# A change to a kernel

A Trainium2 kernel in raw Bass. Each change is traced through the code before it is run; then its result is given, and at the end why.

## The inputs

From the reference program:

~~~python
D_MODEL = 1024
BATCH = 1
SEQ = 512
DEPTH = 1
MIX_WIDTH = D_MODEL
SSM_WIDTH = MIX_WIDTH // 2
ATTN_WIDTH = MIX_WIDTH - SSM_WIDTH
SSM_GROUP = 16
SSM_GROUPS = SSM_WIDTH // SSM_GROUP
SSM_STATE = 64
HEAD_DIM = 64
N_HEADS = ATTN_WIDTH // HEAD_DIM
IDX_HEADS = 8
IDX_DIM = 64
TOPK_MAX = 256
QBLOCK = 32
NUM_BUCKETS = 32
MAX_DISTANCE = 128
EPS = 1e-6
DT_MIN = 1e-3
DT_MAX = 1e-1
SPLITS = (SSM_WIDTH, SSM_WIDTH, ATTN_WIDTH, ATTN_WIDTH, ATTN_WIDTH, ATTN_WIDTH,
          IDX_HEADS * IDX_DIM, IDX_DIM, IDX_HEADS)
IN_WIDTH = 2 * SSM_WIDTH + 4 * ATTN_WIDTH + IDX_HEADS * IDX_DIM + IDX_DIM + IDX_HEADS
POOL_WINDOWS = (2, 4, 8, 16)
N_POOL_GROUPS = len(POOL_WINDOWS)
POOL_GROUP = D_MODEL // 8
POOL_WIDTH = POOL_GROUP * N_POOL_GROUPS
N_HEADS_2 = D_MODEL // HEAD_DIM
N_KV_GROUPS = 2
HEADS_PER_GROUP = N_HEADS_2 // N_KV_GROUPS
ATTN_WIDTH_2 = N_HEADS_2 * HEAD_DIM
N_NSA_BRANCHES = 3
KV_WIDTH = N_NSA_BRANCHES * 2 * N_KV_GROUPS * HEAD_DIM
CMP_BLOCK = 32
def setup_inputs(seed=0):
    out = dict(first_inputs(seed))
    for name, value in second_inputs(seed + 1).items():
        if name != "x":
            out[name + "_2"] = value
    return out
def setup_inputs(seed=0):
    import zlib
    import numpy as np
    out = dict(_drawn_inputs(seed))
    spreads = {}
    factors = {'rel_bias': 4.714,
     'norm_g': 7.694,
     'b_ada': 8.0,
     'q_gain': 8.0,
     'k_gain': 8.0,
     'a_re': 64.0,
     'a_im': 64.0,
     'log_dt': 64.0,
     'b_re': 64.0,
     'b_im': 64.0,
     'c_re': 64.0,
     'c_im': 64.0,
     'w_glu': 3.007,
     'b_glu': 64.0,
     'q_norm_w_2': 38.002,
     'k_norm_w_2': 42.723,
     'cmp_b1_2': 64.0,
     'conv_b_2': 33.856,
     'attn_norm_w_2': 4.286,
     'pool_scale_2': 8.0,
     'cmp_pos_2': 5.92,
     'cmp_w1_2': 3.41,
     'ffn_norm_w_2': 8.0}
    for name, (base, spread) in spreads.items():
        noise = np.random.default_rng([zlib.crc32(name.encode()), seed]).standard_normal(out[name].shape)
        drawn = base * np.exp(spread * noise) if base else spread * noise
        out[name] = __import__('jax').numpy.asarray(drawn.astype(out[name].dtype))
    for name, factor in factors.items():
        out[name] = (out[name] * factor).astype(out[name].dtype)
    return out
~~~

## The kernel

This version passes the check below. Parts that the changes do not touch are left out, as marked.

~~~python
import math
from contextlib import ExitStack
import numpy as np
import concourse.bass as bass
from concourse import mybir
S = 512
D = 1024
KT = D // 128
TT = S // 128
NEG = -1.0e30
TAKEN = -3.0e38
EPS = 1e-6
# ... lines 13 to 20 left out
DFF = 2752
FT = -(-DFF // 128)
SQ2PI = math.sqrt(2.0 / math.pi)
def program(nc, x, c, rel_bias, norm_g, w_ada, b_ada, w_in, q_gain, k_gain, a_re, a_im, log_dt,
# ... lines 25 to 34 left out
    with ctx:
        def sem(name):
            return ctx.enter_context(nc.semaphore(name))
        ARENA = 53200
        arena = ctx.enter_context(nc.sbuf_tensor("arena", [128, ARENA], f32))
        bank = [ctx.enter_context(nc.psum_tensor(f"bank{i}", [128, 512], f32)) for i in range(8)]
        class Zone:
            def __init__(self, at, end=ARENA):
                self.at, self.end = at, end
            def take(self, words, *shape):
                a = arena[:, self.at:self.at + words]
                self.at += words
                assert self.at <= self.end, (self.at, self.end)
                if len(shape) > 1:
                    names = "abcd"[:len(shape)]
                    a = a.rearrange(f"p ({' '.join(names)}) -> p {' '.join(names)}",
                                    **{n: s for n, s in zip(names, shape)})
                return a
# ... lines 53 to 55 left out
        xrow = z.take(4096, TT, D)
# ... lines 57 to 151 left out
        OB0 = z.at
        oT2 = z.take(4096, 8, S)
        mg = z.take(4096, TT, D)
        cvw = z.take(2 * 88, 2, 4, FT)
        cvr = z.take(2 * 128, 2, 128)
        pTc = z.take(2048, TT, 512)
        w3 = arena[:, OB0 - 5120:OB0 - 1024].rearrange("p (k n) -> p k n", k=KT)
        xn2 = arena[:, OB0:OB0 + 4096].rearrange("p (a b) -> p a b", a=TT)
        kcT = arena[:, OB0 - 4096:OB0 - 4096 + 3072].rearrange("p (a g n) -> p a g n", a=2, g=3)
        kvr = arena[:, OB0:OB0 + 2048].rearrange("p (a b) -> p a b", a=TT)
        kdup = arena[:, OB0 + 2048:OB0 + 4096].rearrange("p (a b) -> p a b", a=TT)
        q2b = arena[:, OB0 + 4096:OB0 + 6144].rearrange("p (a b) -> p a b", a=TT)
        kcd = arena[:, OB0 + 6144:OB0 + 8192].rearrange("p (a b) -> p a b", a=TT)
        mT = hT
        z = Zone(BASE)
        aT = z.take(FT * 512, FT, S)
        fc = z.take(4 * 512, 2, 2, 512)
        ft = z.take(2 * 512, 2, 512)
        upS = z.take(2 * 2 * 512, 2, 2, 512)
# ... lines 171 to 177 stand in the diff
        uses = [0] * 8
        def name_proj(*names):
            for n in names:
                b = len(PROJ) % 4
                PROJ[n], PBANK[n], PUSE[n] = len(PROJ), b, uses[b]
                uses[b] += 1
        def name_aux(*names, banks=None):
            for n in names:
                b = 4 + len(AUX) % 4 if banks is None else banks
                AUX[n], ABANK[n], AUSE[n] = len(AUX), b, uses[b]
                uses[b] += 1
        def name_fill(*names, banks=7):
            for n in names:
                FILL[n], FBANK[n], FUSE[n] = len(FILL), banks, uses[banks]
                uses[banks] += 1
        def four(name):
            return [(name, t) for t in range(TT)]
# ... lines 195 to 198 left out
        name_aux("ccol", "lam", "cols", *[("x", k) for k in range(KT)], "c1", "c2", "bt0", "bt1",
                 "rb", "rb2", ("mod", 0), ("mod", 1), ("mod", 2), ("mod", 3), "cols2")
        name_proj(*four("u"), "ki", *four("qi"), *four("k"), *four("v"), *four("q"), *four("z"), *four("az"))
        name_aux(*ssm_names(0), "wi", ("v", 0), *rel_names(0), *rel_names(1), *rel_names(2), ("y", 0), *ssm_names(1),
                 *rel_names(3), ("v", 1), ("y", 1), *ssm_names(2), ("v", 2), *four("kt"), ("y", 2),
                 *ssm_names(3), ("v", 3), *four("qt"), ("y", 3))
# ... lines 205 to 245 left out
        FILL_TILES = four("yp1") + four("m10") + four("m11")
# ... lines 247 to 254 left out
        name_proj(*four("ya0"), *four("ya1"))
# ... lines 256 to 259 left out
        UP_ORDER = [FT - 2, FT - 1] + list(range(FT - 2))
        UP_AT = {j: n for n, j in enumerate(UP_ORDER)}
        NG = FT - 2
# ... lines 263 to 266 left out
        for j in UP_ORDER[:2]:
            for a in range(2):
                TAP[a, j] = len(TAP)
        for J in range(NG // 2 + 1):
            for a in (1, 0):
# ... lines 272 to 279 stand in the diff
            return bank[PBANK[name]]
        def abank(name):
            return bank[ABANK[name]]
        def fbank(name):
            return bank[FBANK[name]]
        def proj_ready(eng, name):
            eng.wait_ge(proj_done, PROJ[name] + 1)
        def aux_ready(eng, name):
            eng.wait_ge(aux_done, AUX[name] + 1)
# ... lines 289 to 302 left out
        def cols_of(w, k0, k1, c0, c1):
            return w[0, k0 * 128:k1 * 128, c0:c1].rearrange("(k p) n -> p k n", p=128)
# ... lines 305 to 307 left out
        def chunk(name, last, kt, n, parts):
            CHUNKS.append((name, last, kt, n, parts))
# ... lines 310 to 319 left out
        for j in range(2):
            chunk(("out", j), ("proj", (f"out{j}", 3)), KT, 512,
                  [(0, 512, lambda j=j: cols_of(w_out, 0, KT, 512 * j, 512 * j + 512))])
        def wchunk(name, last, w, kt, c0, n=512):
            chunk(name, ("proj", last), kt, n, [(0, n, lambda: cols_of(w, 0, kt, c0, c0 + n))])
# ... lines 325 to 328 left out
        chunk("c1", ("aux", ("hid", 1)), 32, 128,
# ... lines 330 to 333 left out
        chunk("yp1", ("fill", ("yp1", 3)), 4, 512, [(0, 512, lambda: cols_of(w_pool_br_2, 0, 4, 512, 1024))])
        for name, c0 in (("m10", OFF_MG + 1024), ("m11", OFF_MG + 1536)):
            chunk(name, ("fill", (name, 3)), KT, 512,
                  [(0, 512, lambda c0=c0: cols_of(w_in_2, 0, KT, c0, c0 + 512))])
# ... lines 338 to 340 left out
        wchunk("wo1", ("wo1", 3), w_o_2, KT, 512)
        for J in (FT // 2 - 1, *range(FT // 2 - 1)):
            n = 256 if J < FT // 2 - 1 else 192
            chunk(("f", J), ("proj", ("fv", FT - 1)) if J == FT // 2 - 1 else ("product", 14 * J + 14), KT, 512,
                  [(0, n, lambda J=J, n=n: cols_of(w_up_2, 0, KT, 256 * J, 256 * J + n)),
# ... lines 346 to 364 stand in the diff
            eng.wait_ge(slot_full[s], full)
            return slot_view(s, kt, n)
        u_dram = nc.dram_tensor("u_dram", (G, GC, L, NCH), f32).ap()
        y_dram = nc.dram_tensor("y_dram", (G, GC, L, NCH), f32).ap()
        rb_one_dram = nc.dram_tensor("rb_one_dram", (8, 640), f32).ap()
# ... lines 370 to 435 left out
        y_skip = sem("y_skip")
        y_tanh = sem("y_tanh")
        z_done = sem("z_done")
        ys_done = sem("ys_done")
# ... lines 440 to 446 stand in the diff
        cvw_done = sem("cvw_done")
        kc_zero = sem("kc_zero")
        pooled_done = sem("pooled_done")
        kgain_done = sem("kgain_done")
# ... lines 451 to 468 left out
        x2_done = sem("x2_done")
        tap_done = sem("tap_done")
        hsum_done = sem("hsum_done")
        wsum_done = sem("wsum_done")
# ... lines 473 to 478 stand in the diff
        x3_done = sem("x3_done")
        out_done = sem("out_done")
        class Steps:
            def __init__(self, eng, s):
# ... lines 483 to 500 left out
        def _(sp_):
# ... lines 502 to 511 left out
            for t in range(TT):
                sp_.dma_start(xrow[:, t, :], x[0, 128 * t:128 * t + 128, :]).then_inc(x_in[t], 16)
            ada_load(0)
            ada_load(1)
            for a, src in enumerate((b_re, b_im)):
                for half in range(2):
                    sp_.dma_start(braw[a][0:32, 1024 * half:1024 * half + 1024],
                                  src[0].rearrange("g p i -> g (p i)")).then_inc(b_in, 16)
            for a, src in enumerate((c_re, c_im, c_re)):
                sp_.dma_start(craw[:, :, a, :], src[0].rearrange("(m g) o p -> (g o) m p", g=8)).then_inc(craw_in, 16)
# ... lines 522 to 527 left out
            sp_.dma_start(wki, cols_of(w_in, 0, KT, 3584, 3656)).then_inc(wki_in, 16)
# ... lines 529 to 553 left out
            for n, (name, last, kt, cols, parts) in enumerate(CHUNKS):
# ... lines 555 to 580 left out
                    ssm_swap(3)
                if name == ("gate", 0):
                    ssm_back(3)
                if name == "kv2":
                    aux_ready(sp_, ("pv", NS1 - 1))
# ... lines 586 to 593 stand in the diff
                        sp_.wait_ge(aux_done, AUX[res] + 1)
                    elif kind == "fill":
                        fill_ready(sp_, res)
                    else:
                        sp_.wait_ge(proj_done, PROJ[res] + 1)
                w = slot_view(n % 2, kt, cols)
                for c0, c1, src in parts:
# ... lines 601 to 617 stand in the diff
            seen = [0, 0]
            def begin_aux(name):
                assert AUX[name] == seen[0], (name, AUX[name], seen)
                seen[0] += 1
                if AUSE[name]:
                    pe.wait_ge(bank_free[ABANK[name]], AUSE[name])
                return bank[ABANK[name]]
            def begin_proj(name):
# ... lines 626 to 629 left out
                return bank[PBANK[name]]
            def one_rows(name, t, chunk_name, act, n=512):
                w = weights(pe, chunk_name)
                kt = w.shape[1]
                ps = begin_proj((name, t))
# ... lines 635 to 637 left out
                mm.then_inc(proj_done, 1)
            def one_cols(name, j, chunk_name, act):
                w = weights(pe, chunk_name)
                kt = w.shape[1]
                ps = begin_proj((name, j))
# ... lines 643 to 645 left out
                mm.then_inc(proj_done, 1)
# ... lines 647 to 652 left out
            def turn(name, blocks, eye=None):
# ... lines 654 to 659 left out
                mm.then_inc(aux_done, 1)
# ... lines 661 to 672 left out
            def u_step(s):
                pe.wait_ge(wu_in[s], 16)
                w = slot_view(0, KT, 512)
                for k in range(4 * s, 4 * s + 4):
# ... lines 677 to 680 left out
                    for j in range(4):
# ... lines 682 to 684 left out
                        if k == KT - 1:
                            mm.then_inc(proj_done, 1)
            def mod_turn(s):
# ... lines 688 to 692 left out
                mm.then_inc(aux_done, 1)
# ... lines 694 to 697 left out
            for a in range(2):
# ... lines 699 to 701 left out
                mm.then_inc(aux_done, 1)
# ... lines 703 to 705 left out
            for name, c0, n in (("rb", 0, 512), ("rb2", 512, 128)):
                pe.matmul(begin_aux(name)[0:8, 0:n], rb_in[0:33, :], onehot[0:33, c0:c0 + n],
                          start=True, stop=True).then_inc(aux_done, 1)
# ... lines 709 to 717 left out
            def ssm_taps(q):
# ... lines 719 to 721 left out
                for a in range(2):
# ... lines 723 to 727 left out
                    mm.then_inc(aux_done, 1)
# ... lines 729 to 735 left out
            def ssm_chunks(q):
# ... lines 737 to 743 left out
                mm.then_inc(aux_done, 1)
            def ssm_out(q):
# ... lines 746 to 754 left out
                mm.then_inc(aux_done, 1)
            def rels(hp):
                for i in range(1, TT):
                    n = 128 * (i + 1)
                    for h in (2 * hp, 2 * hp + 1):
                        r = 64 * (h % 2)
                        pe.matmul(begin_aux(("rel", i, h))[:, 0:n], qiT[r:r + 64, hp, 128 * i:128 * i + 128],
                                  kiT[r:r + 64, 0:n], start=True, stop=True).then_inc(aux_done, 1)
# ... lines 763 to 766 left out
            mm.then_inc(proj_done, 1)
# ... lines 768 to 830 left out
            def pair_values(n):
# ... lines 832 to 835 left out
                for m in range(i + 1):
                    for e in range(2):
                        mm = pe.matmul(ps[64 * e:64 * e + 64, 0:128], v1[:, m, 128 * p + 64 * e:128 * p + 64 * e + 64],
                                       pT[:, n % 2, e, 128 * m:128 * m + 128], start=(m == 0), stop=(m == i),
                                       skip_group_check=True)
                mm.then_inc(aux_done, 1)
            def pair_fill(n):
                for key, k in FILL1_MM[2 * n:2 * n + 2]:
                    kind, j = key
# ... lines 845 to 852 left out
                    s_, _, kt, cols = CH[key if kind == "gate" else "glu"]
# ... lines 854 to 878 left out
            for t in range(TT):
                for j in range(2):
# ... lines 881 to 886 left out
                    mm.then_inc(proj_done, 1)
# ... lines 888 to 890 left out
            for t in range(TT):
# ... lines 892 to 897 left out
                mm.then_inc(proj_done, 1)
# ... lines 899 to 922 left out
            for a in range(2):
# ... lines 924 to 928 left out
                mm.then_inc(aux_done, 1)
# ... lines 930 to 944 left out
            mm.then_inc(aux_done, 1)
# ... lines 946 to 950 left out
            mm.then_inc(aux_done, 1)
# ... lines 952 to 955 left out
            for j in range(4):
                pe.matmul(begin_proj(("ypm", j))[:, :], pwS[:, j, :], plT[:, j, :], start=True, stop=True)\
                    .then_inc(proj_done, 1)
# ... lines 959 to 969 left out
            for i in range(TT + 1):
                if i < TT:
                    for odd in range(2):
# ... lines 973 to 978 left out
                        mm.then_inc(aux_done, 1)
# ... lines 980 to 998 left out
            def sub_values(n):
# ... lines 1000 to 1002 left out
                if b == 0:
                    pe.wait_ge(bank_free[ABANK[key]], AUSE[key])
                    pe.matmul(ps[:, 0:128], vbd[:, g, 128 * (p % 2):128 * (p % 2) + 128],
                              pTc[:, i, 128 * (p // 2):128 * (p // 2) + 128], start=True, stop=False,
                              skip_group_check=True)
# ... lines 1008 to 1016 left out
                else:
                    assert AUX[key] == seen[0], (key, seen)
                    seen[0] += 1
                    mm.then_inc(aux_done, 1)
            def sub_fill(n):
                for m in range(FILL_TO[n - 1] if n else 0, FILL_TO[n]):
# ... lines 1023 to 1027 left out
                    s_, _, kt, cols = CH[key[0]]
# ... lines 1029 to 1093 left out
            for a, key in enumerate(("fg", "fv")):
                up_part(a, key, FT - 2, slice(384, 512)).then_inc(proj_done, 1)
            for a, key in enumerate(("fg", "fv")):
                begin_proj((key, FT - 1))
                up_part(a, key, FT - 1, slice(0, 512)).then_inc(proj_done, 1)
            def up_group(g):
                J, a = g // 2, g % 2
                b0, c0 = 4 * (1 - g % 2), 256 * a
                w = weights(pe, ("f", J))
                A = [[w[:, 4 * n:4 * n + 4, c0 + 128 * m:c0 + 128 * m + 128] for n in range(2)] for m in range(2)]
                B = [[hT[:, 4 * n:4 * n + 4, 256 * m:256 * m + 256] for m in range(2)] for n in range(2)]
                def product(b, left, right, first):
                    ps = bank[b0 + b][:, 0:256]
                    for k in range(4):
                        mm = pe.matmul(ps, left[:, k, :], right[:, k, :], start=(first and k == 0), stop=(k == 3),
                                       skip_group_check=True)
# ... lines 1110 to 1113 left out
                else:
                    pe.wait_ge(block_done, 4 * (g - 2) + 4)
# ... lines 1116 to 1121 left out
                pe.wait_ge(pcopy_done, 4 * g + 1)
                product(0, wS[:, a, 1], hS[:, 1], False)
                pe.wait_ge(pcopy_done, 4 * g + 2)
                product(1, wS[:, a, 3], B[1][1], False)
                pe.wait_ge(pcopy_done, 4 * g + 3)
# ... lines 1127 to 1150 stand in the diff
            for a, src in ((0, a_re), (1, a_im)):
                for half in range(2):
                    act.dma_start(lraw[0:32, a, 64 * half:64 * half + 64], src[0]).then_inc(lam_in, 16)
            for at, n, src in ROWS:
                act.dma_start(colr[at:at + n, :], src).then_inc(rows_in, 16)
            aux_ready(act, "ccol")
            act.activation(silc[:, 8:16], abank("ccol")[:, 0:8], ACT.Tanh, scale=0.5).then_inc(act_tanhc, 1)
            aux_ready(act, "lam")
            act.activation(sp[:, 2:4, :], abank("lam")[:, 0:64].rearrange("p (a b) -> p a b", a=2), ACT.Copy)\
               .then_inc(afree("lam"), 1)
            for t in range(TT):
# ... lines 1162 to 1164 left out
                act.activation(sqx, xrow[:, t, :], ACT.Square, accum_out=stat[:, t:t + 1]).then_inc(sq_done, 1)
            for t in range(TT):
                act.wait_ge(root_done, t + 1)
                act.activation(xrow[:, t, :], xrow[:, t, :], ACT.Copy, scale=stat[:, t:t + 1]).then_inc(xn_done, 1)
            def h_even(k):
                act.wait_ge(mod_done, k // 4 + 1)
                act.activation(hT[:, k, :], hT[:, k, :], ACT.Identity, scale=modc[:, 8 + k:9 + k],
                               bias=modc[:, k:k + 1]).then_inc(ha_ready, 1)
            for k in range(KT):
                aux_ready(act, ("x", k))
                act.activation(hT[:, k, :], abank(("x", k))[:, :], ACT.Copy).then_inc(afree(("x", k)), 1)
# ... lines 1176 to 1186 left out
            for name, c0, n in (("rb", 0, 512), ("rb2", 512, 128)):
                aux_ready(act, name)
                act.activation(rb_row[0:8, c0:c0 + n], abank(name)[0:8, 0:n], ACT.Copy).then_inc(afree(name), 1)
            h_even(0)
            h_even(2)
            for at, n, src in ROWS2:
                act.dma_start(colr[at:at + n, :], src).then_inc(rows2_in, 16)
            for at, src in GCOLS:
                for half in range(2):
                    act.dma_start(colr[at:at + 1, 64 * half:64 * half + 64], src).then_inc(rows2_in, 16)
# ... lines 1197 to 1203 left out
            def ssm_taps(q):
                for a in range(2):
# ... lines 1206 to 1210 left out
                    act.activation(Kx[0:GC, 4 * a:4 * a + 4, 112:240],
                                   abank(("k", q, a))[0:GC, :].rearrange("p (a b) -> p a b", a=4),
                                   ACT.Copy).then_inc(afree(("k", q, a)), 1)
            def ssm_inputs(q):
                for a in range(2):
                    aux_ready(act, ("z", q, a))
                    act.activation(Wn[:, 4 * a:4 * a + 4, :],
                                   abank(("z", q, a))[:, :].rearrange("p (a b) -> p a b", a=4),
                                   ACT.Copy).then_inc(afree(("z", q, a)), 1)
# ... lines 1220 to 1222 left out
            def ssm_chunks(q):
                aux_ready(act, ("v", q))
                if q:
                    act.wait_ge(aux_done, AUX[("y", q - 1)] + 1)
                act.activation(Vb, abank(("v", q))[:, :].rearrange("p (a b) -> p a b", a=QG),
                               ACT.Copy).then_inc(afree(("v", q)), 1)
            def ssm_out(q):
# ... lines 1230 to 1232 left out
                act.activation(Yq[q], abank(("y", q))[:, :].rearrange("p (a b) -> p a b", a=QG),
                               ACT.Copy).then_inc(afree(("y", q)), 1)
            for j in range(4):
                proj_ready(act, ("u", j))
                act.activation(u[:, j, :].rearrange("p (s c) -> p s c", s=L),
                               pbank(("u", j))[:, :].rearrange("p (c s) -> p s c", s=L),
                               ACT.Copy).then_inc(pfree(("u", j)), 1)
            def qi_in(j):
                proj_ready(act, ("qi", j))
                act.activation(qiT[:, j, :], pbank(("qi", j))[:, :], ACT.Copy).then_inc(pfree(("qi", j)), 1)
# ... lines 1243 to 1245 left out
            act.activation(wiT, pbank("ki")[64:72, :], ACT.Copy).then_inc(pfree("ki"), 1)
# ... lines 1247 to 1256 left out
            def az_in(t):
                proj_ready(act, ("az", t))
                act.activation(az[:, t, :], pbank(("az", t))[:, :], ACT.Tanh, scale=0.5).then_inc(az_tanh, 1)
            def z_in(j):
                proj_ready(act, ("z", j))
                act.activation(sz[:, j, :].rearrange("p (s c) -> p s c", s=L),
                               pbank(("z", j))[:, :].rearrange("p (c s) -> p s c", s=L),
                               ACT.Tanh, scale=0.5).then_inc(sz_tanh, 1)
# ... lines 1265 to 1274 left out
            def gelu_tanh(j):
                act.wait_ge(y_skip, j + 1)
                act.activation(gt[:, j % 2, :], gt[:, j % 2, :], ACT.Tanh, scale=SQ2PI * 0.044715).then_inc(y_tanh, 1)
# ... lines 1278 to 1280 left out
            act.activation(wi, abank("wi")[:, 0:32].rearrange("p (a b) -> p a b", a=TT), ACT.Copy,
                           scale=8 ** -0.5).then_inc(afree("wi"), 1)
# ... lines 1283 to 1332 left out
            def pair_exp(n):
                i, p = SUB1[n]
                for e in range(2):
                    act.wait_ge(lg_done, 2 * n + e + 1)
                    buf = pr[:, n % 3, e, 0:128 * (i + 1)]
                    c0, c1 = 16 + 2 * (n % 2) + e, 40 + 2 * (n % 4) + e
                    act.activation(buf, buf, ACT.Exp, scale=-1.0, bias=sml[:, c0:c0 + 1],
                                   accum_out=sml[:, c1:c1 + 1]).then_inc(exp_done, 1)
            def pair_turned(n):
# ... lines 1342 to 1344 left out
                for e in range(2):
                    aux_ready(act, ("pt", n, e))
                    act.activation(pT[:, n % 2, e, 0:128 * (i + 1)], abank(("pt", n, e))[:, 0:128 * (i + 1)],
                                   ACT.Copy).then_inc(afree(("pt", n, e)), 1)
# ... lines 1349 to 1361 left out
            def many_columns_in(key, dst, ms, src=None):
                for m in ms:
                    aux_ready(act, (key, m))
                    act.activation(dst[:, m, :], abank((key, m))[:, :], ACT.Copy).then_inc(afree((key, m)), 1)
# ... lines 1366 to 1383 left out
            def up_in(j):
                proj_ready(act, ("up", j))
                act.activation(upT[:, j, :], pbank(("up", j))[:, :], ACT.Copy).then_inc(pfree(("up", j)), 1)
# ... lines 1387 to 1412 left out
            act.activation(kcmp[:, :, 0:NCMP], abank("kcm")[:, 0:64].rearrange("p (a b) -> p a b", a=2)[:, :, 0:NCMP],
                           ACT.Copy).then_inc(afree("kcm"), 1)
            tanh_rows("m00", mg, 0, (2, 3))
            for j in range(4):
                proj_ready(act, ("ypm", j))
                act.activation(ypT[:, j, :], pbank(("ypm", j))[:, :], ACT.Copy,
                               scale=colv[:, CV_PS + j:CV_PS + j + 1]).then_inc(pfree(("ypm", j)), 1)
# ... lines 1420 to 1429 left out
            def sub_exp(n):
                i, p, b = SUB2[n]
                for e in range(2):
                    act.wait_ge(lg2_done, 2 * n + e + 1)
                    buf = pr2[:, n % 3, e, 0:128 * (i + 1)]
                    c0, c1 = 16 + 2 * (n % 2) + e, 40 + 2 * (n % 4) + e
                    act.activation(buf, buf, ACT.Exp, scale=-1.0, bias=sml[:, c0:c0 + 1],
                                   accum_out=sml[:, c1:c1 + 1]).then_inc(exp2_done, 1)
            def sub_turned(n):
# ... lines 1439 to 1443 left out
                for e in range(2):
                    aux_ready(act, ("pt2", n, e))
                    act.activation(pT2[:, n % 2, e, 0:128 * (i + 1)], abank(("pt2", n, e))[:, 0:128 * (i + 1)],
                                   ACT.Copy).then_inc(afree(("pt2", n, e)), 1)
            for n in range(NS2 + 2):
# ... lines 1449 to 1452 left out
                if n < NS2:
                    for key, t in fill_ends(n):
                        if key != "yp1":
                            fill_ready(act, (key, t))
                            act.activation({"m10": row2, "m11": plT}[key][:, t, :], fbank((key, t))[:, :], ACT.Tanh,
                                           scale=0.5).then_inc(ffree((key, t)), 1)
# ... lines 1459 to 1464 left out
            def up_bias(a, j, src):
                m = src.shape[0]
                n = UP_AT[j]
                if a == 0 and n >= 2:
                    act.wait_ge(act_done, n - 1)
                act.activation(fc[0:m, n % 2, a, :], src, ACT.Identity,
                               scale=cvw[0:m, a, 2, j:j + 1], bias=cvw[0:m, a, 3, j:j + 1]).then_inc(tap_done, 1)
            def up_tanh(j, m=128):
                n = UP_AT[j]
                act.wait_ge(gatec_done, n + 1)
                act.activation(ft[0:m, n % 2, :], fc[0:m, n % 2, 0, :], ACT.Tanh, scale=0.5).then_inc(ftanh_done, 1)
            def up_copies(g):
                b0 = 4 * (1 - g % 2)
                for c, (b, n) in enumerate(((0, 1), (1, 2), (2, 3), (0, 5))):
                    act.wait_ge(product_done, 7 * g + n)
                    act.activation(upP[:, g % 2, c, :], bank[b0 + b][:, 0:256], ACT.Copy).then_inc(pcopy_done, 1)
            act.wait_ge(cvw_done, 2)
            for j, m in ((FT - 2, 128), (FT - 1, 64)):
                for a, key in enumerate(("fg", "fv")):
# ... lines 1484 to 1486 left out
            for J in range(NG // 2 + 1):
                if J:
                    for h in range(2):
                        act.wait_ge(block_done, 4 * (2 * J - 1) + 2 * h + 2)
                        up_bias(1, 2 * J - 2 + h, upS[:, 1, h, :])
                if J < NG // 2:
                    up_copies(2 * J)
                    for h in range(2):
                        act.wait_ge(block_done, 4 * (2 * J) + 2 * h + 2)
                        up_bias(0, 2 * J + h, upS[:, 0, h, :])
# ... lines 1497 to 1502 stand in the diff
            pool.dma_start(onehot[0:33, :], k_bucket).then_inc(onehot_in, 16)
            pool.dma_start(rb_in[0:32, :], rel_bias).then_inc(rb_in_s, 16)
            pool.memset(rb_in[32:33, :], 1.0).then_inc(rb_one, 1)
            pool.wait_ge(rb_one, 1)
# ... lines 1507 to 1515 left out
            def x_roots():
                for t in range(TT):
                    root(slice(t, t + 1))
# ... lines 1519 to 1522 left out
            def consts_load():
# ... lines 1524 to 1528 left out
                for a, src in enumerate(GAINS):
                    pool.dma_start(gains[:, 128 + 64 * a:192 + 64 * a], src.partition_broadcast(128)).then_inc(gains_in, 16)
            for q in range(NQ):
# ... lines 1532 to 1589 left out
                pool.tensor_tensor(Vb, Vb, w2, ALU.subtract).then_inc(s_done, 1)
# ... lines 1591 to 1593 left out
            pool.dma_start(xrow[:, 0:2, :], x_rows[:, 0:2, :]).then_inc(x_again[0], 16)
# ... lines 1595 to 1606 left out
            pool.dma_start(xrow[:, 2:4, :], x_rows[:, 2:4, :]).then_inc(x_again[1], 16)
# ... lines 1608 to 1611 left out
            for a in range(2):
                for tap in range(4):
                    src = conv_w_2[0, tap] if tap < 3 else conv_b_2[0]
                    src = src[DFF * a:DFF * a + DFF]
                    r0 = FT * tap
# ... lines 1617 to 1620 left out
            def pool_mix():
                for j in range(4):
                    proj_out(pool, ("up", j))
                for j, w in enumerate((2, 4, 8, 16)):
                    src, m, flip = upT[:, j, :], 1, 0
                    while m < w:
# ... lines 1627 to 1629 left out
                        src, m, flip = dst, 2 * m, 1 - flip
# ... lines 1631 to 1633 left out
                    pool.tensor_tensor(p_, p_, upT[:, j, :], ALU.subtract).then_inc(pooled_done, 1)
            def rope(x_, cos, sin, shape):
# ... lines 1636 to 1639 left out
                lo = x_[:, :, 0:32] if len(shape) == 3 else x_[:, :, :, 0:32]
                hi = x_[:, :, 32:64] if len(shape) == 3 else x_[:, :, :, 32:64]
# ... lines 1642 to 1672 left out
        def _(v):
# ... lines 1674 to 1698 left out
            def t_(n):
# ... lines 1700 to 1878 left out
            def head_norm(name, gain, done, buf, heads=8, sq=score[:, 0, :]):
# ... lines 1880 to 1886 left out
                for t in range(TT):
# ... lines 1888 to 1893 left out
                    ins.then_inc(done, 1)
# ... lines 1895 to 1955 left out
            def fill1(kind, j):
                if kind == "gate":
                    v.wait_ge(badr_in, 16)
                    fill_ready(v, (kind, j))
                    v.tensor_tensor(gate_b[:, 512 * j:512 * j + 512], fbank((kind, j))[:, :],
                                    badr[:, 512 * j:512 * j + 512], ALU.add).then_inc(ffree((kind, j)), 1)
# ... lines 1962 to 1968 left out
            v.wait_ge(aux_done, AUX[("y", 3)] + 1)
# ... lines 1970 to 1985 left out
            def pair_normed(n):
                i, p = SUB1[n]
                cols, c0, c1 = 128 * (i + 1), 28 + 2 * (n % 2), 40 + 2 * (n % 4)
# ... lines 1989 to 2010 left out
            def row_scaled_one(dst, t):
                v.wait_ge(root_done, roots[0])
                v.tensor_scalar(dst[:, t, :], xrow[:, t, :], stat[:, t:t + 1], None, ALU.mult).then_inc(xn_done, 1)
# ... lines 2014 to 2102 left out
            def compressed_scores(i):
                if i >= 2:
                    v.wait_ge(aux_done, AUX[("cp", i - 2)] + 1)
# ... lines 2106 to 2146 left out
            def sub_normed(n):
                i, p, b = SUB2[n]
                cols, c0, c1 = 128 * (i + 1), 28 + 2 * (n % 2), 40 + 2 * (n % 4)
# ... lines 2150 to 2156 left out
            def sub_out(u):
                i, p, b = SUB2[2 * u]
                aux_ready(v, ("pv2", u))
                v.tensor_copy(oT2[:, p, 128 * i:128 * i + 128], abank(("pv2", u))[:, 0:128])\
# ... lines 2161 to 2180 left out
                    v.scalar_tensor_tensor(buf[:, t, :], buf[:, t, :], 1.0, pbank((f"ya{j}", t))[:, :], ALU.add, ALU.mult)\
                        .then_inc(pfree((f"ya{j}", t)), 1)
                    proj_out(v, (f"ya{j}", t))
                    d = mg[:, t, 512 * j:512 * j + 512]
                    v.tensor_tensor(d, d, buf[:, t, :], ALU.add).then_inc(mg_done, 1)
# ... lines 2186 to 2195 stand in the diff
                v.sem_inc(pfree((f"{name}{j}", t)), 1)
            def x2_square(t):
                half_added("wo", t, 1, x2_done)
                row_square(t, aT[:, 8:10, :].rearrange("p a b -> p (a b)"))
            n_added = [0]
            half_added("wo", 0, 0, x2_done)
            half_added("wo", 1, 0, x2_done)
# ... lines 2203 to 2206 left out
            half_added("wo", 2, 0, x2_done)
# ... lines 2208 to 2211 left out
            half_added("wo", 3, 0, x2_done)
# ... lines 2213 to 2216 left out
            B11, B21 = hT[:, 0:4, 0:256], hT[:, 4:8, 0:256]
            B12, B22 = hT[:, 0:4, 256:512], hT[:, 4:8, 256:512]
# ... lines 2219 to 2224 left out
            v.tensor_tensor(hS[:, 3], B21, hS[:, 1], ALU.subtract).then_inc(hsum_done, 1)
            def weight_sums(g):
                J, a = g // 2, g % 2
# ... lines 2228 to 2230 left out
                A11, A12 = w[:, 0:4, c0:c0 + 128], w[:, 4:8, c0:c0 + 128]
                A21, A22 = w[:, 0:4, c0 + 128:c0 + 256], w[:, 4:8, c0 + 128:c0 + 256]
# ... lines 2233 to 2235 left out
                v.tensor_tensor(wS[:, a, 3], A12, wS[:, a, 1], ALU.subtract).then_inc(wsum_done, 1)
            def up_blocks(g):
                a, b0 = g % 2, 4 * (1 - g % 2)
                p35, p74, p2 = [bank[b0 + b][:, 0:256] for b in range(1, 4)]
                u2 = upP[:, a, 3, :]
# ... lines 2241 to 2243 left out
                v.tensor_tensor(upS[:, a, 0, 0:256], p2, upP[:, a, 0, :], ALU.add).then_inc(block_done, 1)
                v.wait_ge(pcopy_done, 4 * g + 4)
                v.wait_ge(product_done, 7 * g + 6)
                v.tensor_tensor(upS[:, a, 0, 256:512], u2, p35, ALU.add).then_inc(block_done, 1)
                v.tensor_tensor(upS[:, a, 1, 256:512], u2, upP[:, a, 2, :], ALU.add).then_inc(block_done, 1)
                v.wait_ge(product_done, 7 * g + 7)
                v.tensor_tensor(upS[:, a, 1, 0:256], u2, p74, ALU.add).then_inc(block_done, 1)
            def up_taps(a, j, src, m=128):
# ... lines 2252 to 2254 left out
                step(v.scalar_tensor_tensor(f_[:, 1:S], src[:, 0:S - 1], cvw[0:m, a, 1, j:j + 1], f_[:, 1:S],
                                            ALU.mult, ALU.add))
                step(v.scalar_tensor_tensor(f_[:, 2:S], src[:, 0:S - 2], cvw[0:m, a, 0, j:j + 1], f_[:, 2:S],
                                            ALU.mult, ALU.add))
                if a == 0:
                    v.sem_inc(gatec_done, 1)
            def up_act(j, m=128):
                n = UP_AT[j]
                v.wait_ge(ftanh_done, n + 1)
# ... lines 2264 to 2269 stand in the diff
                    up_taps(a, j, pbank((key, j))[0:m, :], m)
                    v.sem_inc(pfree((key, j)), 1)
                up_act(j, m)
            for J in range(NG // 2 + 1):
                if J < NG // 2:
                    weight_sums(2 * J + 1)
                if J:
                    for h in range(2):
                        up_taps(1, 2 * J - 2 + h, upS[:, 1, h, :])
                        up_act(2 * J - 2 + h)
                if J < NG // 2:
                    up_blocks(2 * J)
                    if J < NG // 2 - 1:
# ... lines 2283 to 2293 stand in the diff
        "w_pool_br_2", "w_attn_br_2", "w_o_2", "ffn_norm_w_2", "w_up_2", "conv_w_2", "conv_b_2", "w_down_2"]
def shape_constants():
    f = np.float32
    ident = np.eye(128, dtype=f)
    bucket = np.zeros((33, 640), f)
# ... lines 2299 to 2317 left out
    for i, w in enumerate((2, 4, 8, 16)):
# ... lines 2319 to 2335 left out
~~~

## The check

Each version is built for the chip and then run in the instruction-level simulator with its race detector on. The run must end, and the outputs must be finite and agree with the reference within bounds. A version can fail by a data race, a semaphore race, a deadlock, NaN or inf, wrong values, a read of memory that it has not written, or a refusal by the build. The simulator fills memory that was never written with NaN and refuses most reads of bytes that still belong to an earlier tile.

## Change 1, to the kernel above

~~~diff
--- before.py
+++ after.py
@@ -171,7 +171,14 @@
         upP = z.take(2 * 4 * 256, 2, 4, 256)
         wS = z.take(2 * 4 * 512, 2, 4, 4, 128)
         hS = z.take(4 * 1024, 4, 4, 256)
+        dS = z.take(2 * 4 * 256, 2, 4, 256)
+        dT = z.take(2 * 4 * 256, 2, 4, 256)
+        z = Zone(OB0 + 8192 + 512)
+        dP = z.take(2 * 4 * 256, 2, 4, 256)
         xn3 = arena[:, BASE:BASE + 4096].rearrange("p (a b) -> p a b", a=TT)
+        def down_acc(i, name):
+            n = ("P1", "P5", "P7", "P6", "P2", "P3", "P4", "R").index(name)
+            return bank[4 * (1 - i) + n // 2][:, 256 * (n % 2):256 * (n % 2) + 256]
         PROJ, AUX, FILL = {}, {}, {}
         PBANK, ABANK, FBANK = {}, {}, {}
         PUSE, AUSE, FUSE = {}, {}, {}
@@ -272,8 +279,7 @@
                 for j in ((2 * J - 2, 2 * J - 1) if a else (2 * J, 2 * J + 1)):
                     if 0 <= j < NG:
                         TAP[a, j] = len(TAP)
-        name_aux(*four("dn0"))
-        name_proj(*four("dn1"))
+        NP = 10
         proj_done, aux_done, fill_done = sem("proj_done"), sem("aux_done"), sem("fill_done")
         bank_free = [sem(f"bank_free{b}") for b in range(8)]
         def pbank(name):
@@ -346,19 +352,14 @@
                    (256, 256 + n, lambda J=J, n=n: cols_of(w_up_2, 0, KT, DFF + 256 * J, DFF + 256 * J + n))])
         for a in range(2):
             for b in range(3):
-                last = ("used", 1 + 2 * a + b) if b < 2 else (("aux", "proj")[a], (f"dn{a}", 3))
-                if b < 2:
-                    parts = [(0, 512, lambda a=a, b=b: cols_of(w_down_2, 8 * b, 8 * b + 8, 512 * a, 512 * a + 512))]
-                else:
-                    parts = [("down", a, None)]
-                chunk(("d", a, b), last, 8 if b < 2 else 6, 512, parts)
+                chunk(("d", a, b), ("pair", NP * a + (4, 8, 10)[b]), 8 if b < 2 else 6, 512, [("down", a, b)])
         slot_full = [sem("slot0_full"), sem("slot1_full")]
         CH, count = {}, [0, 0]
         for n, (name, last, kt, cols, parts) in enumerate(CHUNKS):
             if name == "u":
                 CH[name] = (0, 0, kt, cols)
                 continue
-            count[n % 2] += 16 * (2 if parts[0][0] == "down" else len(parts))
+            count[n % 2] += 16 * ((2, 2, 4)[parts[0][2]] if parts[0][0] == "down" else len(parts))
             CH[name] = (n % 2, count[n % 2], kt, cols)
         def weights(eng, name):
             s, full, kt, n = CH[name]
@@ -440,7 +441,6 @@
         kv1_in = sem("kv1_in")
         x_again = [sem(f"x_again{a}") for a in range(2)]
         x1_done = sem("x1_done")
-        chunk_used = sem("chunk_used")
         small_in = sem("small_in")
         pw_in = sem("pw_in")
         conv_in = sem("conv_in")
@@ -473,6 +473,11 @@
         product_done = sem("product_done")
         pcopy_done = sem("pcopy_done")
         block_done = sem("block_done")
+        dsum_done = sem("dsum_done")
+        dpair_done = sem("dpair_done")
+        dlast_done = sem("dlast_done")
+        dcopy_done = sem("dcopy_done")
+        du_done = sem("du_done")
         gatec_done = sem("gatec_done")
         ftanh_done = sem("ftanh_done")
         act_done = sem("act_done")
@@ -586,8 +591,8 @@
                     sp_.dma_start(w3, cols_of(w_in_2, 0, KT, OFF_KV, OFF_KV + 512)).then_inc(kv1_in, 16)
                 if n >= 2:
                     kind, res = CHUNKS[n - 2][1]
-                    if kind == "used":
-                        sp_.wait_ge(chunk_used, res)
+                    if kind == "pair":
+                        sp_.wait_ge(dpair_done, res)
                     elif kind == "product":
                         sp_.wait_ge(product_done, res)
                     elif kind == "aux":
@@ -601,17 +606,26 @@
                     if c0 is None:
                         sp_.dma_start(w[c1, :, :], src()).then_inc(slot_full[n % 2], 16)
                     elif c0 == "down":
-                        wd = w_down_2[0, 2048:DFF, 512 * c1:512 * c1 + 512]
-                        sp_.dma_start(w[:, 0:5, :], wd[0:640, :].rearrange("(k p) n -> p k n", p=128))\
-                           .then_inc(slot_full[n % 2], 16)
-                        sp_.dma_start(w[0:64, 5, :], wd[640:704, :]).then_inc(slot_full[n % 2], 16)
+                        a, b = c1, src
+                        nk = 4 if b < 2 else 2
+                        for h in range(2):
+                            r0 = 128 * (NP * h + 4 * b)
+                            sp_.dma_start(w[:, nk * h:nk * h + nk, :],
+                                          w_down_2[0, r0:r0 + 128 * nk, 512 * a:512 * a + 512]
+                                          .rearrange("(k p) n -> p k n", p=128)).then_inc(slot_full[n % 2], 16)
+                        if b == 2:
+                            for k, r0, m in ((4, 2560, 128), (5, 2688, 64)):
+                                sp_.dma_start(w[0:m, k, :], w_down_2[0, r0:r0 + m, 512 * a:512 * a + 512])\
+                                   .then_inc(slot_full[n % 2], 16)
                     else:
                         sp_.dma_start(w[:, :, c0:c1], src()).then_inc(slot_full[n % 2], 16)
-            for n in range(8):
-                a, t = n // 4, n % 4
-                sp_.wait_ge(x3_done, n + 1)
-                sp_.dma_start(out[0, 128 * t:128 * t + 128, 512 * a:512 * a + 512],
-                              xrow[:, t, 512 * a:512 * a + 512]).then_inc(out_done, 16)
+            for a in range(2):
+                for i in range(2):
+                    for h in range(2):
+                        t = i + 2 * h
+                        sp_.wait_ge(x3_done, 4 * (2 * a + i) + 2 * h + 2)
+                        sp_.dma_start(out[0, 128 * t:128 * t + 128, 512 * a:512 * a + 512],
+                                      xrow[:, t, 512 * a:512 * a + 512]).then_inc(out_done, 16)
             sp_.wait_ge(out_done, 128)
         @block.tensor
         def _(pe):
@@ -1127,24 +1141,63 @@
                 product(2, A[1][1], hS[:, 3], False)
             for g in range(NG):
                 up_group(g)
-            pe.wait_ge(block_done, 4 * (NG - 2) + 4)
+            def down_product(a, i, name, left, right, first, last):
+                mm = pe.matmul(down_acc(i, name), left, right, start=first, stop=last, skip_group_check=True)
+                if (i, name) == (1, "P4"):
+                    mm.then_inc(dpair_done, 1)
+                elif last:
+                    mm.then_inc(dlast_done, 1)
+            def down_pair(a, p):
+                n, b = NP * a + p, p // 4
+                nk = 4 if b < 2 else 2
+                if a == 0:
+                    pe.wait_ge(act_done, p + NP + 3)
+                w = weights(pe, ("d", a, b))
+                kp, kq = p - 4 * b, nk + p - 4 * b
+                first, last = p == 0, p == NP - 1
+                pe.wait_ge(dsum_done, n + 1)
+                for i in range(2):
+                    if first and a == 0:
+                        pe.wait_ge(block_done, 4 * (NG - 2 + i) + 4)
+                    lo, hi = slice(128 * i, 128 * i + 128), slice(256 + 128 * i, 384 + 128 * i)
+                    A11, A12, A22 = aT[:, p, lo], aT[:, p + NP, lo], aT[:, p + NP, hi]
+                    s_ = [dS[:, n % 2, m, lo] for m in range(4)]
+                    t_ = [dT[:, n % 2, m, :] for m in range(4)]
+                    B11, B21, B22 = w[:, kp, 0:256], w[:, kq, 0:256], w[:, kq, 256:512]
+                    if first and a:
+                        pe.wait_ge(dcopy_done, 3 * i + 3)
+                    down_product(a, i, "P1", A11, B11, first, last)
+                    down_product(a, i, "P5", s_[0], t_[0], first, last)
+                    down_product(a, i, "P7", s_[2], t_[2], first, last)
+                    if first and a:
+                        pe.wait_ge(du_done, i + 1)
+                    down_product(a, i, "P6", s_[1], t_[1], first, last)
+                    if first and a:
+                        pe.wait_ge(x3_done, 4 * i + 1)
+                    down_product(a, i, "P2", A12, B21, first, last)
+                    if first and a:
+                        pe.wait_ge(x3_done, 4 * i + 2)
+                    down_product(a, i, "P3", s_[3], B22, first, last)
+                    if first and a:
+                        pe.wait_ge(x3_done, 4 * i + 4)
+                    down_product(a, i, "P4", A22, t_[3], first, last)
+            def down_rest(a):
+                if a == 0:
+                    pe.wait_ge(act_done, 2)
+                w = weights(pe, ("d", a, 2))
+                for i in range(2):
+                    for k, m in ((FT - 2, 128), (FT - 1, 64)):
+                        for h, names in enumerate((("P2", "P3"), ("P4", "R"))):
+                            left = aT[0:m, k, 256 * h + 128 * i:256 * h + 128 * i + 128]
+                            for c, name in enumerate(names):
+                                pe.matmul(down_acc(i, name), left, w[0:m, k - FT + 6, 256 * c:256 * c + 256],
+                                          start=(name == "R" and m == 128), stop=(name == "R" and m == 64),
+                                          skip_group_check=True)
             for a in range(2):
-                if a:
-                    pe.wait_ge(block_done, 4 * NG)
-                banks = [(begin_aux, begin_proj)[a]((f"dn{a}", t)) for t in range(TT)]
-                for b in range(3):
-                    w = weights(pe, ("d", a, b))
-                    if a == 0:
-                        pe.wait_ge(act_done, min(8 * b + 10, FT))
-                    for t in range(TT):
-                        for k in range(8 * b, min(8 * b + 8, FT)):
-                            m = 128 if k < FT - 1 else 64
-                            mm = pe.matmul(banks[t][:, :], aT[0:m, k, 128 * t:128 * t + 128], w[0:m, k - 8 * b, :],
-                                           start=(k == 0), stop=(k == FT - 1))
-                        if b == 2:
-                            mm.then_inc((aux_done, proj_done)[a], 1)
-                    if b < 2:
-                        mm.then_inc(chunk_used, 1)
+                for p in range(NP):
+                    if p == 8:
+                        down_rest(a)
+                    down_pair(a, p)
         @block.scalar
         def _(act):
             step = Steps(act, act_step)
@@ -1497,6 +1550,13 @@
                     up_copies(2 * J + 1)
                     for h in range(2):
                         up_tanh(2 * J + h)
+            for a in range(2):
+                for i in range(2):
+                    if a:
+                        act.wait_ge(x3_done, 4 * i + 4)
+                    for n, name in enumerate(("P1", "P5", "P7")):
+                        act.wait_ge(dlast_done, 13 * a + 7 * i + n + 1)
+                        act.activation(dP[:, i, n, :], down_acc(i, name), ACT.Copy, scale=0.5).then_inc(dcopy_done, 1)
         @block.gpsimd
         def _(pool):
             step = Steps(pool, pool_step)
@@ -2186,10 +2246,6 @@
             def half_added(name, t, j, done):
                 d = xrow[:, t, 512 * j:512 * j + 512]
                 n_added[0] += 1
-                if (name, j) == ("dn", 0):
-                    aux_ready(v, ("dn0", t))
-                    v.scalar_tensor_tensor(d, abank(("dn0", t))[:, :], 0.5, d, ALU.mult, ALU.add).then_inc(done, 1)
-                    return
                 proj_ready(v, (f"{name}{j}", t))
                 v.scalar_tensor_tensor(d, pbank((f"{name}{j}", t))[:, :], 0.5, d, ALU.mult, ALU.add).then_inc(done, 1)
                 v.wait_ge(done, n_added[0])
@@ -2264,6 +2320,53 @@
                 step(v.scalar_tensor_tensor(ft[0:m, n % 2, :], ft[0:m, n % 2, :], 1.0, fc[0:m, n % 2, 0, :],
                                             ALU.add, ALU.mult))
                 v.tensor_tensor(aT[0:m, j, :], ft[0:m, n % 2, :], fc[0:m, n % 2, 1, :], ALU.mult).then_inc(act_done, 1)
+            def down_sums(n):
+                a, p = n // NP, n % NP
+                b = p // 4
+                if a == 0:
+                    v.wait_ge(act_done, p + NP + 3)
+                if n >= 2:
+                    v.wait_ge(dpair_done, n - 1)
+                w = weights(v, ("d", a, b))
+                kp, kq = p - 4 * b, (4 if b < 2 else 2) + p - 4 * b
+                A11, A12, A21, A22 = [aT[:, p + NP * c, 256 * h:256 * h + 256] for h in range(2) for c in range(2)]
+                B11, B12, B21, B22 = [w[:, k, 256 * c:256 * c + 256] for k in (kp, kq) for c in range(2)]
+                s_ = [dS[:, n % 2, m, :] for m in range(4)]
+                t_ = [dT[:, n % 2, m, :] for m in range(4)]
+                v.tensor_tensor(s_[0], A21, A22, ALU.add)
+                v.tensor_tensor(t_[0], B12, B11, ALU.subtract)
+                v.tensor_tensor(s_[2], A11, A21, ALU.subtract)
+                step(v.tensor_tensor(t_[2], B22, B12, ALU.subtract))
+                v.tensor_tensor(s_[1], s_[0], A11, ALU.subtract)
+                step(v.tensor_tensor(t_[1], t_[2], B11, ALU.add))
+                v.tensor_tensor(s_[3], A12, s_[1], ALU.subtract)
+                v.tensor_tensor(t_[3], B21, t_[1], ALU.subtract).then_inc(dsum_done, 1)
+            def down_out(a, i):
+                p1, p5, p7, u2 = [dP[:, i, n, :] for n in range(4)]
+                (x11, x12), (x21, x22) = [[xrow[:, i + 2 * h, 512 * a + 256 * c:512 * a + 256 * c + 256] for c in range(2)]
+                                          for h in range(2)]
+                n0 = 13 * a + 7 * i
+                v.wait_ge(dcopy_done, 6 * a + 3 * i + 3)
+                v.tensor_tensor(x11, x11, p1, ALU.add)
+                v.tensor_tensor(x12, x12, p5, ALU.add)
+                step(v.tensor_tensor(x22, x22, p5, ALU.add))
+                v.wait_ge(dlast_done, n0 + 4)
+                v.scalar_tensor_tensor(u2, down_acc(i, "P6"), 0.5, p1, ALU.mult, ALU.add).then_inc(du_done, 1)
+                v.wait_ge(du_done, 2 * a + i + 1)
+                v.tensor_tensor(x12, x12, u2, ALU.add)
+                step(v.tensor_tensor(p7, p7, u2, ALU.add))
+                v.tensor_tensor(x21, x21, p7, ALU.add)
+                step(v.tensor_tensor(x22, x22, p7, ALU.add))
+                v.wait_ge(dlast_done, n0 + 5)
+                v.scalar_tensor_tensor(x11, down_acc(i, "P2"), 0.5, x11, ALU.mult, ALU.add).then_inc(x3_done, 1)
+                v.wait_ge(dlast_done, n0 + 6)
+                v.scalar_tensor_tensor(x12, down_acc(i, "P3"), 0.5, x12, ALU.mult, ALU.add).then_inc(x3_done, 1)
+                v.scalar_tensor_tensor(x22, down_acc(i, "R"), 0.5, x22, ALU.mult, ALU.add).then_inc(x3_done, 1)
+                if i:
+                    v.wait_ge(dpair_done, NP * a + NP)
+                else:
+                    v.wait_ge(dlast_done, n0 + 7)
+                v.scalar_tensor_tensor(x21, down_acc(i, "P4"), 0.5, x21, ALU.mult, ALU.add).then_inc(x3_done, 1)
             weight_sums(0)
             for j, m in ((FT - 2, 128), (FT - 1, 64)):
                 for a, key in enumerate(("fg", "fv")):
@@ -2283,11 +2386,19 @@
                         weight_sums(2 * J + 2)
                     for h in range(2):
                         up_taps(0, 2 * J + h, upS[:, 0, h, :])
+                    if J == NG // 2 - 1:
+                        down_sums(0)
+                        down_sums(1)
                     up_blocks(2 * J + 1)
-            n_added = [0]
-            for j in range(2):
-                for t in range(TT):
-                    half_added("dn", t, j, x3_done)
+            for n in range(2, NP + 1):
+                down_sums(n)
+            down_out(0, 0)
+            down_sums(NP + 1)
+            down_out(0, 1)
+            for n in range(NP + 2, 2 * NP):
+                down_sums(n)
+            down_out(1, 0)
+            down_out(1, 1)
 _INS = ["x", "c", "rel_bias", "norm_g", "w_ada", "b_ada", "w_in", "q_gain", "k_gain", "a_re", "a_im", "log_dt",
         "b_re", "b_im", "c_re", "c_im", "d_skip", "w_glu", "b_glu", "w_out", "attn_norm_w_2", "w_in_2",
         "pool_w_2", "pool_scale_2", "q_norm_w_2", "k_norm_w_2", "cmp_pos_2", "cmp_w1_2", "cmp_b1_2", "cmp_w2_2",
~~~

### Trace

1. The diff, hunk by hunk.
 - Layout: adds `dS`, `dT` (2048 words each) after `hS`, `dP` at `OB0 + 8704`, and `down_acc`, which packs eight accumulators per `i` into four banks as two 256-column halves.
 - Names: the `dn0`/`dn1` bank uses go; `NP = 10`.
 - Chunks: the `d` chunks release on `("pair", …)`, and their slot counts become 2, 2, 4 DMAs.
 - Semaphores: `chunk_used` goes; `dsum_done`, `dpair_done`, `dlast_done`, `dcopy_done`, `du_done` come.
 - Sync: waits `dpair_done`, loads the `down` parts, and reorders the output stores on `x3_done`.
 - Tensor: `down_product`, `down_pair`, `down_rest` replace the plain loop.
 - Scalar: copies P1, P5, P7 into `dP`, scaled by 0.5.
 - Vector: loses the `dn` arm; gains `down_sums`, `down_out` and a new tail.

2. Is the algebra right? S1=A21+A22, S2=S1−A11, S3=A11−A21, S4=A12−S2; `t_[2]`=B22−B12, `t_[1]`=`t_[2]`+B11, `t_[3]`=B21−`t_[1]`. Then x11 gets P1+P2, x12 gets P1+P6+P5+P3, x21 gets P1+P6+P7+P4, and x22 gets P1+P6+P7+P5+R. These are the Winograd forms with the sign of T4 folded into P4. The rest tiles 20 and 21 go into P2, P3, P4, R as direct products. The formulas hold if every accumulator sums its ten pairs.

3. Chunk slots. The counts 2, 2, 4 match two half loads plus, for b=2, tiles of 128 and 64 rows. Rows: b=2, h=0 starts at 1024 and h=1 at 2304, two tiles each; then 2560 and 2688+64=2752=DFF. Chunk `(d,0,2)` reuses the slot of `(d,0,0)` after `dpair_done` 4, `(d,1,0)` loads after `dpair_done` 8, `(d,1,1)` after `dpair_done` 10. Vector also reads `w`, but pair n follows `dsum_done` n+1, so `dpair_done` covers that read.

4. `act_done` values. Tiles 20 and 21 are produced first, so tile j gives j+3. Pair p needs tile p+10, hence p+13 = `p + NP + 3`. At J=9 Vector has finished tile 17 (20), enough for `down_sums(0)` and `(1)`, needing 13 and 14.

5. Deadlock around the seam. `down_sums(2)` waits for pair 0, which needs `block_done` 76 and 80; `up_blocks(19)` is issued earlier. `down_out(0,0)` needs `dcopy_done` 3, from pair 9, whose sums 0 to 9 are already issued. `down_sums(11)` waits `dpair_done` 10, that is pair 9, which needs nothing later. Pair 10 needs `dsum_done` 11 (issued before `down_out(0,0)`), then `du_done` 1 and 2 and `x3_done` up to 8, from `down_out(0,0)` and `(0,1)`. The last sum, n=19, waits for pair 17. No cycle is visible.

6. Buffer reuse. `dS[:, n % 2]` is rewritten at n after `dpair_done` n−1, that is pair n−2 complete. `dP` is rewritten for a=1 after `x3_done` 4i+4, behind all Vector reads of it. `dlast_done` gets seven increments for i=0 and six for i=1, thirteen per a, as `13*a+7*i` assumes. The stores wait for 2 and 4 within each block; x11 and x12 are counted by 2, x22 and x21 by 4. These close.

7. Space. `dP` starts 80 words past the start of `pTc` and ends 80 words past its end. `pTc` belongs to the finished attention. The numerical value of `OB0` is left out, so the bound cannot be formed.

8. PSUM grouping: do two accumulators that share a bank keep their sums? Order P1, P5, P7, P6, P2, P3, P4, R gives bank offsets 0,0,1,1,2,2,3,3. For i=0 these are banks 4 to 7. At p=0, `start=first` is true for each of the seven products. P1 writes bank 4 columns 0–255 with start; P5 then writes columns 256–511 of the same bank with start. The Trainium skill's page on PSUM states that `first_mm` clears the written bits of the whole 2 KiB bank over the quadrants written, not only of the columns written, and that a later write without it overwrites where the bit is clear. All outputs cover 128 partitions, so all four quadrants are cleared.

9. Follow that. After P5 at p=0, P1's data are present but its bits are clear. At p=1, P1 runs with start false and overwrites: pair 0 is lost. P1 then accumulates pairs 1 to 9. P7 loses pair 0 to P6's start, and P2 loses pair 0 to P3's. `skip_group_check=True` only silences a check; it changes no flag. Printed old code such as `product` keeps one accumulator in each bank and starts it once, so it did not meet this.

10. Bank 7 for i=0 is worse. P4 accumulates pairs 0 to 7. In `down_rest`, for k=20, P4 adds without start; then R runs with `start=(name == "R" and m == 128)` and clears the bank's bits. For k=21, P4 with start false overwrites its sum with the 64-row product. Pairs 0 to 7 and tile 20 vanish from P4 and so from x21. The same happens for i=1 and for a=1. No memset or reordering in the printed code prevents it. The lost terms are a large share of the quarter outputs.

11. Bank sharing across engines. On pair 9, P1's last matmul increments `dlast_done` and Scalar reads bank 4's first half; Tensor goes straight on to P5 in bank 4's second half. Nothing orders the two. Similarly Vector reads P2 while P3 is still being written, and R while P4 is. The skill's PSUM page says different addresses in one bank and quadrant still collide. By bytes the accesses are disjoint, so whether this counts as a race depends on the detector working by bank or by address, which the lines do not show.

12. Ranking. Steps 8 to 10 lose partial sums on every schedule and give finite, wrong output. Step 11 is a bank conflict that would be reported earlier if the detector works by bank. The written-bit loss is certain from the flags, so wrong values is the forecast, with a data race the main alternative.

Verdict before the run: it gives wrong values (chance of passing: 17 in 100).

### Result

The version failed with a data race.

~~~text
PsumBankConflict: PSUM bank conflict (core 0): Activation READ(bank4) and the earlier PE WRITE(bank4) both use PSUM bank 4, partitions 0-31, and nothing orders them: the earlier instruction is PE instruction #3124 and engine Activation is only synchronized with PE instructions through #3123.
Prior Instruction I-4836 :  PE Matmult out=[dt.float32@bank4_set+256:[[512, 128], [1, 256]]] in=[dt.float32@arena_set+48096:[[53200, 128], [1, 256]], dt.float32@arena_set+46048:[[53200, 128], [1, 128]]] start_tensor_calc=False stop_tensor_calc=True tile_size=(128, 128) tile_position=(0, 0)  update:S[dlast_done]++1
Current Instruction I-6558 : ACT Activation wait:S[dlast_done]>=1 out=[dt.float32@arena_set+50464:[[53200, 128], [1, 256]]] in=[dt.float32@bank4_set:[[512, 128], [1, 256]], 0, 0.5, 0] func=ActivationFunctionType.Copy  update:S[dcopy_done]++1
~~~

## Trying a fix

Step 11 found it: PE #3124, I-4836, is P5 in bank4's second half; I-6558 is Scalar's P1 copy, waiting `dlast_done` 1, reaching #3123. Waits must cover whole banks, both directions. Steps 8 to 10 also hold: only each bank's first product may start.

~~~diff
--- before.py
+++ after.py
@@ -1143,5 +1143,6 @@
                 up_group(g)
             def down_product(a, i, name, left, right, first, last):
-                mm = pe.matmul(down_acc(i, name), left, right, start=first, stop=last, skip_group_check=True)
+                mm = pe.matmul(down_acc(i, name), left, right, start=first and name in ("P1", "P7", "P2", "P4"),
+                               stop=last, skip_group_check=True)
                 if (i, name) == (1, "P4"):
                     mm.then_inc(dpair_done, 1)
@@ -1169,13 +1170,11 @@
                     down_product(a, i, "P1", A11, B11, first, last)
                     down_product(a, i, "P5", s_[0], t_[0], first, last)
-                    down_product(a, i, "P7", s_[2], t_[2], first, last)
                     if first and a:
                         pe.wait_ge(du_done, i + 1)
+                    down_product(a, i, "P7", s_[2], t_[2], first, last)
                     down_product(a, i, "P6", s_[1], t_[1], first, last)
                     if first and a:
-                        pe.wait_ge(x3_done, 4 * i + 1)
+                        pe.wait_ge(x3_done, 4 * i + 2)
                     down_product(a, i, "P2", A12, B21, first, last)
-                    if first and a:
-                        pe.wait_ge(x3_done, 4 * i + 2)
                     down_product(a, i, "P3", s_[3], B22, first, last)
                     if first and a:
@@ -1192,5 +1191,5 @@
                             for c, name in enumerate(names):
                                 pe.matmul(down_acc(i, name), left, w[0:m, k - FT + 6, 256 * c:256 * c + 256],
-                                          start=(name == "R" and m == 128), stop=(name == "R" and m == 64),
+                                          start=False, stop=(name == "R" and m == 64),
                                           skip_group_check=True)
             for a in range(2):
@@ -1555,6 +1554,6 @@
                     if a:
                         act.wait_ge(x3_done, 4 * i + 4)
-                    for n, name in enumerate(("P1", "P5", "P7")):
-                        act.wait_ge(dlast_done, 13 * a + 7 * i + n + 1)
+                    for n, (name, m) in enumerate((("P1", 2), ("P5", 2), ("P7", 4))):
+                        act.wait_ge(dlast_done, 13 * a + 7 * i + m)
                         act.activation(dP[:, i, n, :], down_acc(i, name), ACT.Copy, scale=0.5).then_inc(dcopy_done, 1)
         @block.gpsimd
@@ -2358,13 +2357,12 @@
                 v.tensor_tensor(x21, x21, p7, ALU.add)
                 step(v.tensor_tensor(x22, x22, p7, ALU.add))
-                v.wait_ge(dlast_done, n0 + 5)
+                v.wait_ge(dlast_done, n0 + 6)
                 v.scalar_tensor_tensor(x11, down_acc(i, "P2"), 0.5, x11, ALU.mult, ALU.add).then_inc(x3_done, 1)
-                v.wait_ge(dlast_done, n0 + 6)
                 v.scalar_tensor_tensor(x12, down_acc(i, "P3"), 0.5, x12, ALU.mult, ALU.add).then_inc(x3_done, 1)
-                v.scalar_tensor_tensor(x22, down_acc(i, "R"), 0.5, x22, ALU.mult, ALU.add).then_inc(x3_done, 1)
                 if i:
                     v.wait_ge(dpair_done, NP * a + NP)
                 else:
                     v.wait_ge(dlast_done, n0 + 7)
+                v.scalar_tensor_tensor(x22, down_acc(i, "R"), 0.5, x22, ALU.mult, ALU.add).then_inc(x3_done, 1)
                 v.scalar_tensor_tensor(x21, down_acc(i, "P4"), 0.5, x21, ALU.mult, ALU.add).then_inc(x3_done, 1)
             weight_sums(0)
~~~

Each read now follows the last write into its bank, and each write of the second half of columns follows that bank's last read. Only P1, P7, P2 and P4 start at pair 0, so their partners overwrite on cleared bits. Counts are unchanged, and no later wait feeds an earlier one, so deadlock looks unlikely. What remains is a fault in left-out lines or in the words under `dP`, hidden until now. Chance of passing: 84 in 100.

The patched version passed the check.

The patched version passes; it was not run on a chip. It cures the bank conflict with real orderings on each shared bank, before the reads and before the `a` = 1 writes. It gives up overlap: the P1 copy no longer runs beside P5's last matmul, nor P2's read beside P3's. The kept wait `dcopy_done, 3 * i + 3` before P1 is stricter than bank sharing needs. The changed start flags were not tested alone.

## Why change 1 failed

The rule is that engines must be ordered per PSUM bank and quadrant, not per address; the Trainium skill's PSUM page gives it, and the check enforces it. Before the change, each `dn0` and `dn1` product filled a bank of its own, read after its last matmul.

A chip could be harmed too, where accesses overlap in time: that page reports errors at disjoint columns and mostly wrong data for colliding reads.

The trace in hindsight. Step 11 found the exact pair, then left open whether the detector works "by bank or by address". The page that step 11 itself cites says that different addresses in one bank and quadrant collide, and the run shows that the check counts by bank: it reported the conflict, not wrong values. Step 12 still ranked wrong values first.

Step 11 also listed too few pairs. P7's copy against P6's write was missed. So were the `a` = 1 writes: P7 is written before `pe.wait_ge(du_done, i + 1)` while Vector may read P6, and P2 after `x3_done` 4i+1 while Vector may read P3. Step 6's "These close" is true of what it lists, SBUF buffers, counters and output stores; no step checked the reuse of the PSUM banks.

Steps 8 to 10 name a second fault, which follows from the page but was not run alone.

To carry over. When a change packs two accumulators into the same quadrants of one PSUM bank, check that every access by one engine to either half is ordered, before or after, against every access by another engine to both halves, the writes that reuse the bank included. Disjoint columns do not separate two engines.
